# A change to a kernel

A Trainium2 kernel in raw Bass. Each change is traced through the code before it is run; then its result is given, and at the end why.

## The inputs

From the reference program:

~~~python
D_MODEL = 1024
BATCH = 1
SEQ = 1024
DEPTH = 1
DEC_BATCH = 8
DEC_SEQ = 1
PAST_LEN = 8192
PAGE_SIZE = 128
RWKV_HEAD_DIM = 64
RWKV_HEADS = D_MODEL // RWKV_HEAD_DIM
RWKV_WIDTH = RWKV_HEADS * RWKV_HEAD_DIM
LORA_DECAY = max(32, int(round(1.8 * D_MODEL ** 0.5 / 32)) * 32)
LORA_ICLR = max(32, int(round(1.8 * D_MODEL ** 0.5 / 32)) * 32)
LORA_VRES = max(32, int(round(1.3 * D_MODEL ** 0.5 / 32)) * 32)
RWKV_GN_EPS = 64e-5
GLA_HEADS = 4
GLA_KEY_WIDTH = D_MODEL // 2
GLA_VAL_WIDTH = D_MODEL
GLA_DK = GLA_KEY_WIDTH // GLA_HEADS
GLA_DV = GLA_VAL_WIDTH // GLA_HEADS
GLA_GATE_RANK = 16
GLA_GATE_NORMALIZER = 16.0
GLA_CHUNK = 64
GLA_NORM_EPS = 1e-5
FFN_HIDDEN = ((((8 * D_MODEL + 2) // 3) + 255) // 256) * 256
NORM_EPS = 1e-6
SHIFT_SIZES = (RWKV_WIDTH, RWKV_WIDTH, RWKV_WIDTH, LORA_DECAY, LORA_ICLR)
REST_SIZES = (GLA_KEY_WIDTH, GLA_KEY_WIDTH, GLA_VAL_WIDTH, GLA_GATE_RANK, D_MODEL, D_MODEL)
N_SHIFT = sum(SHIFT_SIZES)
def setup_inputs(seed: int = 0) -> dict:
    key = jax.random.key(seed)
    ks = iter(jax.random.split(key, 40))
    f32 = jnp.float32
    def nrm(shape, scale):
        return jax.random.normal(next(ks), shape, f32) * scale
    def unif(shape, lo, hi):
        return jax.random.uniform(next(ks), shape, f32, lo, hi)
    L, Lv, D = DEPTH, DEPTH - 1, D_MODEL
    return {
        'x_prompt': nrm((BATCH, SEQ, D), 1.0),
        'x_sample': nrm((DEC_BATCH, DEC_SEQ, D), 1.0),
        'state_shift': nrm((L, DEC_BATCH, D), 1.0),
        'state_wkv': nrm((L, DEC_BATCH, RWKV_HEADS, RWKV_HEAD_DIM, RWKV_HEAD_DIM), 0.05),
        'state_gla': nrm((L, DEC_BATCH, GLA_HEADS, GLA_DK, GLA_DV), 0.05),
        'norm_mix': 1.0 + nrm((L, D), 0.05),
        'w_in': nrm((L, D, N_IN), D ** -0.5),
        'mu_shift': unif((L, N_SHIFT), 0.0, 1.0),
        'rwkv_w0': unif((L, RWKV_WIDTH), -6.0, -1.0),
        'rwkv_w2': nrm((L, LORA_DECAY, RWKV_WIDTH), 0.5 * LORA_DECAY ** -0.5),
        'rwkv_a0': nrm((L, RWKV_WIDTH), 0.1),
        'rwkv_a2': nrm((L, LORA_ICLR, RWKV_WIDTH), 0.5 * LORA_ICLR ** -0.5),
        'rwkv_k_k': 0.85 + nrm((L, RWKV_WIDTH), 0.05),
        'rwkv_k_a': 1.0 + nrm((L, RWKV_WIDTH), 0.05),
        'rwkv_r_k': nrm((L, RWKV_HEADS, RWKV_HEAD_DIM), 0.1),
        'rwkv_lnx_g': 1.0 + nrm((L, RWKV_WIDTH), 0.05),
        'rwkv_lnx_b': nrm((L, RWKV_WIDTH), 0.01),
        'vres_w1': nrm((Lv, D, LORA_VRES), D ** -0.5),
        'vres_mu': unif((Lv, LORA_VRES), 0.0, 1.0),
        'vres_w2': nrm((Lv, LORA_VRES, RWKV_WIDTH), 0.5 * LORA_VRES ** -0.5),
        'vres_v0': nrm((Lv, RWKV_WIDTH), 0.1),
        'gla_a2': nrm((L, GLA_GATE_RANK, GLA_KEY_WIDTH), GLA_GATE_RANK ** -0.5),
        'gla_ab': nrm((L, GLA_KEY_WIDTH), 0.01),
        'gla_norm_g': 1.0 + nrm((L, GLA_DV), 0.05),
        'w_o': nrm((L, D, D), D ** -0.5),
        'norm_ffn': 1.0 + nrm((L, D), 0.05),
        'ffn_w_gu': nrm((L, D, 2 * FFN_HIDDEN), D ** -0.5),
        'ffn_w_down': nrm((L, FFN_HIDDEN, D), FFN_HIDDEN ** -0.5),
        'norm_final': 1.0 + nrm((D,), 0.05),
    }
def setup_inputs(seed=0):
    import zlib
    import numpy as np
    out = dict(_drawn_inputs(seed))
    spreads = {}
    factors = {'rwkv_lnx_b': 8.0, 'gla_ab': 8.0}
    for name, (base, spread) in spreads.items():
        noise = np.random.default_rng([zlib.crc32(name.encode()), seed]).standard_normal(out[name].shape)
        drawn = base * np.exp(spread * noise) if base else spread * noise
        out[name] = jnp.asarray(drawn.astype(out[name].dtype))
    for name, factor in factors.items():
        out[name] = (out[name] * factor).astype(out[name].dtype)
    return out
~~~

## The kernel

This version passes the check below. Parts that the changes do not touch are left out, as marked.

~~~python
from contextlib import ExitStack
import concourse.bass as bass
from concourse import mybir
F32 = mybir.dt.float32
F32R = mybir.dt.float32r
I32 = mybir.dt.int32
ACT = mybir.ActivationFunctionType
ALU = mybir.AluOpType
AX_X = mybir.AxisListType.X
P = 128
D = 1024
KT = D // P
T = 1024
NS = 8
TS = T + NS
XC = T + 2 * NS
HD = 64
NP = D // P
CR = 64
NC = T // CR
GH = 4
DK = 128
DV = 256
VT = DV // P
CG = 128
NG = T // CG
F = 2816
FT = F // P
NORM_EPS = 1e-6
GN_EPS = 64e-5
GLA_EPS = 1e-5
GATE_NORM = 16.0
HALF_DECAY = 0.5 * float(2.718281828459045) ** -0.5
XB = [(0, 348), (348, 346), (694, 346)]
XT = [(0, 348), (348, 346), (694, 338)]
TB = [(0, 344), (344, 344), (688, 344)]
PB = [(0, 342), (342, 342), (684, 340)]
LEVELS = [2, 4, 8, 16, 32]
C_ONES, C_BONES, C_ID, C_IDS, C_NIDS = 0, 128, 256, 384, 448
C_MG, C_MK, C_ML, C_M2, C_M2T, C_OFF = 512, 640, 768, 832, 896, 960
C_MGB = C_OFF + 64 * len(LEVELS)
C_OFFB = C_MGB + 128
C_RR = C_OFFB + 128 * len(LEVELS)
C_RG = C_RR + T
C_CAUSAL = C_RG + T
C_DELTA = C_CAUSAL + 128
C_EPS = C_DELTA + NS
NCONST = C_EPS + 3
(P_MUR, P_MUK, P_MUV, P_W0, P_A0, P_KK, P_KA, P_RK, P_LNG, P_LNB) = range(10)
P_CMUR, P_CMUK, P_CMUV, P_HW0, P_HA0, P_CKA = range(10, 16)
NPAR = 16
W_R, W_K, W_V, W_G = 0, 1024, 2048, 3072
W_LORA = 4096
WP = 4224
G_Q, G_K, G_V, G_B = 0, 1024, 2048, 4096
WG = 6144
def hybrid_step(nc, xT, prevT, gains, consts, w_lo, w_glo, mu_lo, w_gla, w_gla2, glapar, w_pair, par,
                gla_s, wkv_s, w_o, w_gu, w_d, yT, shT, wkvp, glap, wkvs, glas):
    with ExitStack() as ctx:
        def rounded(name, off, n):
            with ExitStack() as below:
                if off:
                    below.enter_context(nc.sbuf_tensor(name + "_below", [P, off], F32))
                return below.enter_context(nc.sbuf_tensor(name, [P, n], F32R))
        A0 = 24832 + NCONST + 3 * KT
        A0 += -A0 % 8
        WOUT, WFFN = A0 + 8264, 24832 + C_BONES
        MGHR = [rounded(f"merged_high{kt}", kt * TS, TS) for kt in range(KT)]
        MGLR = [rounded(f"merged_low{kt}", 8320 + kt * TS, TS) for kt in range(KT)]
        WOHR = [rounded(f"wo_high{j}", WOUT + 1024 * j, D) for j in range(2)]
        WOLR = [rounded(f"wo_low{j}", WOUT + 2048 + 1024 * j, D) for j in range(2)]
        XHR = MGHR
        XLR = [rounded(f"x_low{kt}", 8256 + kt * TS, TS) for kt in range(KT)]
        WGHR = [rounded(f"gate_up_high{q}", WFFN + 2048 * q, D) for q in range(2)]
        WGLR = [rounded(f"gate_up_low{q}", WFFN + 2048 * q + 1024, D) for q in range(2)]
        arena = ctx.enter_context(nc.sbuf_tensor("arena", [P, 53200], F32))
        bank = [ctx.enter_context(nc.psum_tensor(f"bank{n}", [P, 512], F32)) for n in range(8)]
        def sem(name):
            return ctx.enter_context(nc.semaphore(name))
        def at(off, *dims):
            n = 1
            for d in dims:
                n *= d
            assert off + n <= 53200
            v = arena[:, off:off + n]
            if len(dims) == 1:
                return v
            names = "abcd"[:len(dims)]
            return v.rearrange("p (" + " ".join(names) + ") -> p " + " ".join(names),
                               **{names[j]: dims[j] for j in range(1, len(dims))})
        XN = at(0, KT, XC)
        MG = at(8320, KT, TS)
        WB = at(16576, WG)
        PAR = at(22720, NP, NPAR)
        MULO = at(22880, 2)
        GPAR = at(22882, GH + VT)
        CUR = at(22890, 24)
        GCUR = at(22914, 1)
        LO = at(22920, XC)
        SMALL = 23960
        CON = at(24832, NCONST)
        ONES = CON[:, C_ONES:C_ONES + 128]
        BONES = CON[:, C_BONES:C_BONES + 128]
        IDF = CON[:, C_ID:C_ID + 128]
        IDS = CON[:, C_IDS:C_IDS + 64]
        NIDS = CON[:, C_NIDS:C_NIDS + 64]
        GAINS = at(24832 + NCONST, 3, KT)
        EPS = [CON[:, C_EPS + j:C_EPS + j + 1] for j in range(3)]
        N_SQ = [at(A0 + 1032 * j, TS) for j in range(2)]
        N_RS = at(A0 + 2064, TS)
        N_WLO = at(A0 + 3096, KT, 128)
        N_T0 = at(A0 + 4120, 1 + XC)
        N_WGLO = at(A0 + 5168, KT, 16)
        o = A0
        def take(n):
            nonlocal o
            s = o
            o += n + (-n % 8)
            return s
        GLO = at(take(XC), XC)
        E0 = at(take(TS), TS)
        LA = at(take(TS), TS)
        GB = at(take(T), T)
        EPG = at(take(T), T)
        EMG = at(take(T), T)
        GK_ = at(take(TS), TS)
        GQ_ = at(take(TS), TS)
        TGB = at(take(2 * TS), VT, TS)
        VTM = at(take(9 * DV), 9, DV)
        ATT = at(take(T), NG, CG)
        KTM = at(take(T), NG, CG)
        OG = at(take(2 * TS), VT, TS)
        SP = [at(take(DV), DV) for _ in range(2)]
        SF = at(take(DV), DV)
        GSQ = at(take(2 * TS), VT, TS)
        GS0 = at(take(NS * DV), NS, DV)
        VEXP = at(take(NS * DV), NS, DV)
        GKS = at(take(128), 128)
        GA2 = at(take(128), 128)
        GDM = at(take(NG), NG)
        GDE = at(take(NG), NG)
        GF = at(take(NG), NG)
        GAS = at(take(NS), NS)
# ... lines 144 to 147 left out
        X_ = at(t0ofs, NC, CR)
        kofs = take(TS)
        K = at(kofs, TS)
        R = at(take(TS), TS)
        V = at(take(TS), TS)
        aofs = take(TS)
        A = at(aofs, TS)
        BE = at(aofs, T)
        PPB = [at(aofs + 1024 * j, 8, 2 * CR) for j in range(2)]
        KE = at(take(T), T)
        ldofs = take(TS)
        LD = at(ldofs, TS)
        B = at(ldofs, T)
        PP = at(ldofs, NC, CR)
        KP = at(take(TS), TS)
        KP_END = o
        EM = at(take(TS), TS)
        epofs = take(NC * 65)
        EP = at(epofs, NC, 65)
        GTB = [at(epofs, 8, 2 * CR), at(16576 + WP, 8, 2 * CR)]
        RK = at(take(TS), TS)
        TG = at(take(TS), TS)
        O = at(take(T), T)
        AR = at(take(2 * T), NC, 2, CR)
        GT = at(take(T), NC, CR)
        AK = at(take(2 * T), NC, 2, CR)
        Y = at(take(T), NC, CR)
        YB = [at(take(T), 8, 2 * CR), CON[:, C_RG:C_RG + T].rearrange("p (a b) -> p a b", b=2 * CR)]
        VTT = at(take(T), NC, CR)
        KTT = at(take(T), NC, CR)
        BTT = at(take(T), NC, CR)
        SS = [at(take(HD), HD) for _ in range(2)]
        SD = at(take(HD), HD)
        RH = at(take(HD), HD)
        U = at(take(HD), HD)
        DC = at(take(NC), NC)
        LNP = at(take(2), 2)
        pair_end = o
        assert max(gla_end, pair_end) <= 53200, (gla_end, pair_end)
        Q_R, Q_KP, Q_V, Q_KK, Q_KA, Q_W = range(6)
        SV = at(SMALL, 6, NP, NS)
        SB = at(SMALL + 384, NP, NS)
        STG = at(SMALL + 448, NP, NS)
        SO = at(SMALL + 512, NP, NS)
        SM_END = SMALL + 576
# ... lines 193 to 197 left out
        QQ = at(s_, 6, HD)
        SA = at(s_ + 384, HD)
        OO = at(s_ + 448, HD)
        ST = at(s_ + 512, 8)
        O2 = at(s_ + 520, 2 * HD)
        OSQ = at(s_ + 648, HD)
        assert s_ + 712 <= 22720 and KP_END >= A0 + 8192
        MGH = at(0, KT, TS)
        assert KP_END == WOUT
        f_ = WOUT
        WOH = [at(f_ + 1024 * j, KT, 128) for j in range(2)]
        WOL = [at(f_ + 2048 + 1024 * j, KT, 128) for j in range(2)]
        F_SQ = [at(A0 + TS * kt, TS) for kt in range(KT)]
        F_RS = at(f_ + 4096, TS)
        XH = at(0, KT, TS)
        XL = at(8256, KT, TS)
        H = at(16576, KT, TS)
        w_ = WFFN
        WGH = [at(w_ + 2048 * j, KT, 128) for j in range(2)]
        WGL = [at(w_ + 2048 * j + 1024, KT, 128) for j in range(2)]
        assert C_BONES + 4096 <= C_EPS and C_ONES + 128 <= C_BONES
        f0 = A0
        ACTV = at(f0, FT, TS)
        assert f0 + FT * TS <= 53200, f0
        KH = FT // 2
        WD0 = [at(w_ + 2048 * j, KH, 128) for j in range(2)]
        WD = [at(8320 + 4096, FT, 128), at(8320, FT, 128)]
        Y_SQ = [at(TS * kt, TS) for kt in range(KT)]
        Y_RS = at(WFFN, TS)
# ... lines 227 to 229 left out
        out_of = [sem(f"bank{b}_evacuated") for b in range(3)]
# ... lines 231 to 277 left out
        gram_in = sem("gram_inputs_ready")
# ... lines 279 to 281 left out
        gram_ready = sem("gram_ready")
# ... lines 283 to 288 left out
        s_done, s_ready, s_scaled = sem("state_update_done"), sem("state_ready"), sem("state_scaled")
        o_done, o_ready = sem("pair_out_done"), sem("pair_out_ready")
# ... lines 291 to 313 left out
        J_NORM, J_LO, J_GLO = 1, 2, 3
        J_GLA, PER_GLA = 3, 6
        J_PAIR, PER_PAIR = J_GLA + GH * PER_GLA, 10
        J_WO = J_PAIR + NP * PER_PAIR
        J_N2 = J_WO + KT + 1
        J_FFN = J_N2
        J_DOWN = J_FFN + 2 * FT
        J_N3 = J_DOWN + KT + 1
        SLOTS = 3 * NC
        PRODUCTS = [(job, b, kt, n) for job, n in (("W", 1), ("A", 1), ("K", KT), ("R", KT), ("N", 1), ("V", KT))
                    for b in range(3) for kt in range(n)]
        def slot(m):
            return m * (SLOTS - 2) // len(PRODUCTS)
        ends = {(job, b): slot(m) for m, (job, b, kt, n) in enumerate(PRODUCTS) if kt == n - 1}
        JOB = {"W": 1, "A": 2, "K": 3, "R": 4, "N": 5, "V": 6}
        def base(i):
            return J_PAIR if isinstance(i, int) and i == 0 else i * PER_PAIR + (J_PAIR - 2)
        YBANK = (7, 4)
# ... lines 332 to 392 left out
        def _(pool):
# ... lines 394 to 405 left out
            with pool.Fori(0, NP) as i:
                pool.wait_ge(s_ready, i * (NC + 1) + (NC + 1))
                pool.nop(nofuse=True)
                pool.dma_start(wkvp[i, :, :], SS[0]).then_inc(s_stored, 16)
            pool.wait_ge(sv_ready, 12)
            nc.gpsimd.tensor_tensor(S1, QQ[:, Q_V, :].unsqueeze(2).to_broadcast([P, HD, HD]),
                                    QQ[:, Q_KP, :].unsqueeze(1).to_broadcast([P, HD, HD]), ALU.mult).then_inc(pool_step, 1)
        @block.tensor
        def _(pe):
            def mm(out, lhsT, rhs, start, stop):
                return nc.tensor.matmul(out, lhsT, rhs, start=start, stop=stop)
            def gate(s, value):
                pe.wait_ge(s, value)
                pe.nop(nofuse=True)
            def project(weight, src, blocks, before):
                for b, (c0, n) in enumerate(blocks):
                    gate(out_of[b], before)
                    for kt in range(KT):
                        last = mm(bank[b][0:weight(kt).shape[1], 0:n], weight(kt), src[:, kt, c0:c0 + n],
                                  kt == 0, kt == KT - 1)
                    last.then_inc(done[b], 1)
# ... lines 427 to 513 left out
            HALVES = [slice(64 * e, 64 * e + 64) for e in range(2)]
# ... lines 515 to 534 left out
            def chunk_step(i, c, stage):
                S = SS[c % 2]
# ... lines 537 to 542 left out
                if stage == 1:
                    if c == 0:
                        gate(inv_yb, i * 24 + 24)
                    gate(rhs_ready, i * NC + (c + 1))
                    mm(bank[4][:, 0:HD], YB[c // 8][:, c % 8, :], RH, True, True).then_inc(u_done, 1)
                if stage == 2:
                    gate(u_ready, i * NC + (c + 1))
                    for r in HALVES:
                        mm(bank[5][r, 0:HD], KTT[r, c, :], VTT[r, c, :], True, False)
                        last = mm(bank[5][r, 0:HD], BTT[r, c, :], U[r, :], False, True)
                    last.then_inc(s_done, 1)
                    ob = bank[6 + c // 8]
                    cols = slice((c % 8) * CR, (c % 8 + 1) * CR)
                    for r in HALVES:
                        mm(ob[r, cols], VTT[r, c, :], AK[r, c, 1, :], True, False)
                        mm(ob[r, cols], S[r, :], AR[r, c, 1, :], False, False)
                        last = mm(ob[r, cols], U[r, :], GT[r, c, :], False, True)
                    last.then_inc(o_done, 1)
            def head_sums(src, blocks, before):
                for b, (c0, n) in enumerate(blocks):
                    gate(out_of[b], before)
                    mm(bank[b][:, 0:n], BONES, src[:, c0:c0 + n], True, True).then_inc(done[b], 1)
            def merge_gate(m, before):
                b, kt = divmod(m, KT)
                c0, n = XT[b]
                if kt == 0:
                    gate(out_of[b], before)
                last = mm(bank[b][:, 0:n], WB[:, W_G + kt * 128:W_G + kt * 128 + 128],
                          XN[:, kt, c0:c0 + n], kt == 0, kt == KT - 1)
                if kt == KT - 1:
                    last.then_inc(done[b], 1)
            def chunk_products(i, previous):
                job = base(i) + 6
                if previous:
                    gate(o_ready, (i - 1) * 2 + 2)
                    head_sums(O, PB, job)
                    job = job + 1
                gate(gram_in, i * 4 + 4)
                for n_, (src, idn) in enumerate(((V, IDS), (KE, IDS), (BE, NIDS))):
                    for hf in range(2):
                        m = 2 * n_ + hf
                        if m >= 2:
                            gate(tr_ready, i * 6 + (m - 1))
                        for c in range(8):
                            for r in HALVES:
                                last = mm(bank[6 + m % 2][r, c * CR:(c + 1) * CR],
                                          src[r, (8 * hf + c) * CR:(8 * hf + c + 1) * CR], idn[r, :], True, True)
                        last.then_inc(tr_done, 1)
                for q in range(4):
                    if q:
                        gate(gram_ready, i * 12 + 3 * q)
                    for g, src in ((3, BE), (4, KE)):
                        for c in range(4):
                            for r in HALVES:
                                cc = 4 * q + c
                                last = mm(bank[g][r, c * 128:(c + 1) * 128], src[r, cc * CR:(cc + 1) * CR],
                                          AR[r, cc, :, :].rearrange("p a t -> p (a t)"), True, True)
                        last.then_inc(gram_done, 1)
                    for c in range(4):
                        for r in HALVES:
                            cc = 4 * q + c
                            last = mm(bank[5][r, c * CR:(c + 1) * CR], AR[r, cc, 0, :],
                                      BE[r, cc * CR:(cc + 1) * CR], True, True)
                    last.then_inc(gram_done, 1)
                if previous:
                    gate(var_sq, i)
                    head_sums(EM[:, 0:T], PB, job)
                    job = job + 1
                gate(tr_ready, i * 6 + 6)
                LAST = len(LEVELS) - 1
# ... lines 613 to 665 left out
            last.then_inc(sv_done, 1)
            pe.wait_ge(o_ready, 2 * NP)
            head_sums(O, PB, J_WO - 2)
            pe.wait_ge(var_sq, NP)
# ... lines 670 to 672 left out
            def split_products(b, n, wh, wl, xh, xl, c0):
                for kt in range(KT):
                    hi = wh[:, kt * P:kt * P + P]
                    xs = [x[kt][:, c0:c0 + n] for x in (xh, xl)]
                    mm(bank[b][:, 0:n], hi, xs[0], kt == 0, False)
                    mm(bank[b][:, 0:n], hi, xs[1], False, False)
                    last = mm(bank[b][:, 0:n], wl[:, kt * P:kt * P + P], xs[0], False, kt == KT - 1)
                last.then_inc(done[b], 1)
# ... lines 681 to 687 left out
            def mean_square(sq, bufs, before):
                for kt in range(KT):
                    pe.wait_ge(sq, kt + 1)
                    for b, (c0, n) in enumerate(TB):
                        if kt == 0:
                            pe.wait_ge(out_of[b], before)
                        last = mm(bank[b][:, 0:n], ONES, bufs[kt][:, c0:c0 + n], kt == 0, kt == KT - 1)
                        if kt == KT - 1:
                            last.then_inc(done[b], 1)
# ... lines 697 to 714 left out
            def down(m, odd, loads):
                gate(wd_loaded[odd], loads)
                for b, (c0, n) in enumerate(TB):
                    gate(out_of[b], m + J_DOWN)
                    for kt in range(FT):
                        last = mm(bank[b][:, 0:n], WD[odd][:, kt, :], ACTV[:, kt, c0:c0 + n], kt == 0, kt == FT - 1)
                    last.then_inc(done[b], 1)
# ... lines 722 to 727 left out
        def _(act):
            def f(out, in_, func, bias=0.0, scale=1.0):
                return nc.scalar.activation(out, in_, func, bias=bias, scale=scale)
# ... lines 731 to 749 left out
            with act.Fori(0, GH) as h:
                j0 = h * PER_GLA + J_GLA
                act.wait_ge(g_head, h + 1)
                for b, (c0, n) in enumerate(XT):
                    act.wait_ge(done[b], j0 + 1)
                    f(E0[:, c0:c0 + n], bank[b][:, 0:n], ACT.Abs, GCUR).then_inc(g_abs, 1)
                act.wait_ge(g_abs, h * 3 + 3)
# ... lines 757 to 759 left out
                for vt in range(VT):
                    for b, (c0, n) in enumerate(XT):
                        act.wait_ge(done[b], j0 + (2 + vt))
                        f(TGB[:, vt, c0:c0 + n], bank[b][:, 0:n], ACT.Tanh, scale=0.5).then_inc(out_of[b], 1)
                act.wait_ge(g_scan, h + 1)
# ... lines 765 to 787 left out
                for b, (c0, n) in enumerate(TB):
                    act.wait_ge(done[b], j0 + 6)
                    f(E0[:, c0:c0 + n], bank[b][:, 0:n], ACT.Sqrt, EPS[2], 1.0 / DV).then_inc(out_of[b], 1)
            def first_phase(i, s):
                j0 = base(i)
                def tanh(dst, job, b, bias):
                    c0, n = XT[b]
                    act.wait_ge(done[b], j0 + JOB[job])
                    f(dst[:, c0:c0 + n], bank[b][:, 0:n], ACT.Tanh, CUR[:, bias:bias + 1], 0.5).then_inc(out_of[b], 1)
                def mix(job, b, mu):
                    c0, n = XB[b]
                    act.wait_ge(done[b], j0 + JOB[job])
                    if job != "K" and b == 0:
                        act.wait_ge(out_of[2], j0 + (4 if job == "V" else 3))
                    f(T0[:, 1 + c0:1 + c0 + n], bank[b][:, 0:n], ACT.Copy, scale=CUR[:, mu:mu + 1]).then_inc(mu_ready, 1)
                def squares_of_k():
                    act.wait_ge(out_of[2], j0 + 3)
                    f(EM, K, ACT.Square, scale=CUR[:, P_KK:P_KK + 1]).then_inc(ksq, 1)
                def root(b):
                    c0, n = TB[b]
                    act.wait_ge(done[b], j0 + JOB["N"])
                    f(EM[:, c0:c0 + n], bank[b][:, 0:n], ACT.Sqrt).then_inc(out_of[b], 1)
                def decays():
                    act.wait_ge(ldr, i + 1)
                    f(EP[:, :, 1:65], B.rearrange("p (c t) -> p c t", t=CR), ACT.Exp).then_inc(ept, 1)
                    f(SV[:, Q_W, i, :], LD[:, T:TS], ACT.Exp).then_inc(ept, 1)
                def inverse_decays():
                    act.wait_ge(kk_ready, i + 1)
                    f(EM[:, 0:T], B, ACT.Exp, scale=-1.0).then_inc(ept, 1)
                for b in range(3):
                    if s == ends["W", b] + 1:
                        tanh(LD, "W", b, P_HW0)
                    if s == ends["A", b] + 1:
                        tanh(A, "A", b, P_HA0)
                    for job, mu in (("K", P_MUK), ("R", P_MUR), ("V", P_MUV)):
                        if s == ends[job, b] + 1:
                            mix(job, b, mu)
                    if s == ends["N", b] + 1:
                        root(b)
                if s == ends["A", 2] + 3:
                    decays()
                if s == ends["K", 2] + 2:
                    squares_of_k()
                if s == SLOTS:
                    inverse_decays()
            def chunk_side(i, s):
                c = s // 3
                if s % 3 == 0:
                    act.wait_ge(s_ready, i * (NC + 1) + (c + 1))
                    f(SD, SS[c % 2], ACT.Copy, scale=DC[:, c:c + 1]).then_inc(s_scaled, 1)
                if s % 3 == 2 and c % 8 == 7:
                    act.wait_ge(o_done, i * NC + (c + 1))
                    nc.scalar.copy(O[:, (c - 7) * CR:(c + 1) * CR], bank[6 + c // 8][:, :]).then_inc(o_ready, 1)
            def norm_square(i, job):
                act.wait_ge(out_of[2], job)
                f(EM[:, 0:T], O, ACT.Square).then_inc(var_sq, 1)
            def norm_root(i, job):
                for b, (c0, n) in enumerate(PB):
                    act.wait_ge(done[b], job)
                    f(EM[:, c0:c0 + n], bank[b][:, 0:n], ACT.Sqrt, EPS[1], 1.0 / HD).then_inc(out_of[b], 1)
            def second_phase(i, previous):
                job = base(i) + 6
                act.wait_ge(gram_in, i * 4 + 4)
                for n_, dst in enumerate((VTT, KTT, BTT)):
                    for hf in range(2):
                        m = 2 * n_ + hf
                        act.wait_ge(tr_done, i * 6 + (m + 1))
                        nc.scalar.copy(dst[:, 8 * hf:8 * hf + 8, :].rearrange("p a b -> p (a b)"),
                                       bank[6 + m % 2][:, :]).then_inc(tr_ready, 1)
                if previous:
                    norm_square(i, job + 1)
                    norm_root(i, job + 2)
                    job = job + 2
                for lv in range(len(LEVELS) + 1):
                    for hf in range(2):
                        act.wait_ge(inv_yr, i * 11 + (1 if lv == 0 else 2 * lv + hf))
                        for e in range(2):
                            r = slice(64 * e, 64 * e + 64)
                            nc.scalar.copy(YB[hf][r, :, r], Y[r, 8 * hf:8 * hf + 8, :]).then_inc(inv_yb, 1)
                    for b, (c0, n) in enumerate(XT):
                        if lv != (3, 4, 4)[b]:
                            continue
                        if previous and b == 0:
                            act.wait_ge(merged, i)
                        act.wait_ge(done[b], job + 1)
                        f(TG[:, c0:c0 + n], bank[b][:, 0:n], ACT.Tanh, scale=0.5).then_inc(out_of[b], 1)
            act.wait_ge(p_start, 1)
            for s in range(SLOTS + 1):
                first_phase(0, s)
            second_phase(0, False)
            with act.Fori(1, NP) as i:
                act.wait_ge(p_start, i + 1)
                for s in range(SLOTS):
                    chunk_side(i - 1, s)
                    first_phase(i, s)
                first_phase(i, SLOTS)
                second_phase(i, True)
            for s in range(SLOTS):
                chunk_side(NP - 1, s)
            act.wait_ge(sv_done, 1)
            for g in range(3):
                for q in range(2):
                    for e in range(2):
                        nc.scalar.copy(QQ[64 * e:64 * e + 64, 2 * g + q, :],
                                       bank[3][64 * q:64 * q + 64, g * P + 64 * e:g * P + 64 * e + 64]).then_inc(sv_ready, 1)
# ... lines 893 to 901 left out
            def wo_high(m):
                act.wait_ge(wo_loaded[m % 2], 16 * (m // 2 + 1))
                nc.scalar.copy(WOHR[m % 2][:, :], WOL[m % 2].rearrange("p k n -> p (k n)")).then_inc(wo_hi, 1)
# ... lines 905 to 909 left out
            def squares(bufs, ready, job, kt):
                act.wait_ge(out_of[2], job + kt + 1)
                f(bufs[kt], H[:, kt, :], ACT.Square).then_inc(ready, 1)
            def inverse_roots(dst, job):
                for b, (c0, n) in enumerate(TB):
                    act.wait_ge(done[b], job)
                    f(dst[:, c0:c0 + n], bank[b][:, 0:n], ACT.Ln, EPS[0], 1.0 / D).then_inc(out_of[b], 1)
                for b, (c0, n) in enumerate(TB):
                    act.wait_ge(out_of[b], job)
                    f(dst[:, c0:c0 + n], dst[:, c0:c0 + n], ACT.Exp, scale=-0.5).then_inc(rs_ready, 1)
            for kt in range(KT):
                if kt + 2 < KT:
# ... lines 922 to 924 left out
            def gate_up_high(ft, q):
                act.wait_ge(gu_loaded[q], ft * 16 + 16)
                nc.scalar.copy(WGHR[q][:, :], WGL[q].rearrange("p k n -> p (k n)")).then_inc(gu_hi, 1)
            def silu(ft):
                for b, (c0, n) in enumerate(TB):
                    act.wait_ge(done[b], ft * 2 + (J_FFN + 1))
                    f(ACTV[:, ft, c0:c0 + n], bank[b][:, 0:n], ACT.Silu).then_inc(out_of[b], 1)
# ... lines 932 to 946 left out
        def _(dve):
            V_ = nc.vector
            steps = [0]
            def step(ins):
                ins.then_inc(v_step, 1)
                steps[0] += 1
                dve.wait_ge(v_step, steps[0])
            def loop_step(i, per):
                base, n = steps[0], [0]
                def inner(ins):
                    ins.then_inc(v_step, 1)
                    n[0] += 1
                    dve.wait_ge(v_step, i * per + (base + n[0]))
                def end(passes):
                    assert n[0] == per, n[0]
                    steps[0] = base + per * passes
                return inner, end
            def over(a, n):
                return a.unsqueeze(1).to_broadcast([a.shape[0], n, a.shape[1]])
            def each(a, n):
                return a.unsqueeze(2).to_broadcast([a.shape[0], a.shape[1], n])
# ... lines 968 to 977 left out
            for kt in range(KT):
                V_.scalar_tensor_tensor(XN[:, kt, 0:TS], XN[:, kt, 0:TS], GAINS[:, 0, kt:kt + 1], N_RS,
                                        ALU.mult, ALU.mult).then_inc(xn_ready, 1)
            def shift(dst, t0, rest, ready, job):
                for b, (c0, n) in enumerate(XB):
                    dve.wait_ge(mu_ready, ready(b))
                    m = min(n, T - c0)
                    ins = V_.scalar_tensor_tensor(dst[:, c0:c0 + m], bank[b][:, 0:m], rest, t0[:, c0:c0 + m],
                                                  ALU.mult, ALU.add)
                    if b == 2:
                        ins = V_.scalar_tensor_tensor(dst[:, T:TS], bank[b][:, T - c0:TS - c0], rest,
                                                      t0[:, 1 + TS:1 + XC], ALU.mult, ALU.add)
                    ins.then_inc(out_of[b], 1)
# ... lines 991 to 997 left out
            with dve.Fori(0, GH) as h:
# ... lines 999 to 1003 left out
                for b, (c0, n) in enumerate(XT):
                    dve.wait_ge(g_abs, h * 3 + (b + 1))
                    V_.tensor_scalar(LA[:, c0:c0 + n], bank[b][:, 0:n], GCUR, 0.0, ALU.add, ALU.min).then_inc(out_of[b], 1)
                dve.wait_ge(out_of[2], j0 + 1)
                dve.wait_ge(g_ln, h + 1)
                st(V_.tensor_tensor(LA, LA, E0, ALU.subtract))
# ... lines 1010 to 1017 left out
                for b, (c0, n) in enumerate(XT):
                    dve.wait_ge(done[b], j0 + 4)
                    m = min(n, T - c0)
                    ins = V_.tensor_tensor(GK_[:, c0:c0 + m], bank[b][:, 0:m], EMG[:, c0:c0 + m], ALU.mult)
# ... lines 1022 to 1024 left out
                for b, (c0, n) in enumerate(XT):
                    dve.wait_ge(done[b], j0 + 5)
                    m = min(n, T - c0)
                    ins = V_.scalar_tensor_tensor(GQ_[:, c0:c0 + m], bank[b][:, 0:m], DK ** -0.5, EPG[:, c0:c0 + m],
# ... lines 1029 to 1054 left out
                for b in range(3):
                    dve.wait_ge(out_of[b], j0 + 6)
                st(V_.reciprocal(E0, E0))
                for vt in range(VT):
# ... lines 1059 to 1066 left out
            def par1(j):
                return CUR[:, j:j + 1]
            def first_phase(i, s, st):
                j0 = base(i)
                mu0 = i * 9 + 3
                def log_decay():
                    for b in range(3):
                        dve.wait_ge(out_of[b], j0 + 1)
                    st(V_.tensor_scalar(LD, LD, -HALF_DECAY, -HALF_DECAY, ALU.mult, ALU.add))
                    V_.tensor_tensor_scan(B, CON[:, C_RR:C_RR + T], B, 0.0, ALU.mult, ALU.add).then_inc(ldr, 1)
                def rate():
                    for b in range(3):
                        dve.wait_ge(out_of[b], j0 + 2)
                    st(V_.tensor_scalar(A, A, 0.5, 0.5, ALU.mult, ALU.add))
                    st(V_.tensor_scalar(KP, A, par1(P_KA), par1(P_CKA), ALU.mult, ALU.add))
                def shift_block(dst, job, b, rest):
                    c0, n = XB[b]
                    dve.wait_ge(mu_ready, mu0 + (3 * "KRV".index(job) + b + 1))
                    m = min(n, T - c0)
                    ins = V_.scalar_tensor_tensor(dst[:, c0:c0 + m], bank[b][:, 0:m], par1(rest), T0[:, c0:c0 + m],
                                                  ALU.mult, ALU.add)
                    if b == 2:
                        ins = V_.scalar_tensor_tensor(dst[:, T:TS], bank[b][:, T - c0:TS - c0], par1(rest),
                                                      T0[:, 1 + TS:1 + XC], ALU.mult, ALU.add)
                    ins.then_inc(out_of[b], 1)
                def scale_k():
                    dve.wait_ge(out_of[2], j0 + 3)
                    st(V_.tensor_tensor(KP, KP, K, ALU.mult))
                def unit_k(b):
                    c0, n = TB[b]
                    dve.wait_ge(out_of[b], j0 + 5)
                    st(V_.tensor_scalar(EM[:, c0:c0 + n], EM[:, c0:c0 + n], 1e-12, None, ALU.max))
                    st(V_.reciprocal(EM[:, c0:c0 + n], EM[:, c0:c0 + n]))
                def kk():
                    V_.scalar_tensor_tensor(K, K, par1(P_KK), EM, ALU.mult, ALU.mult).then_inc(kk_ready, 1)
                    dve.wait_ge(kk_ready, i + 1)
                    st(V_.tensor_tensor(A, K, A, ALU.mult))
                def keep_samples():
                    dve.wait_ge(out_of[2], j0 + 6)
                    for q, src in ((Q_R, R), (Q_KP, KP), (Q_KK, K), (Q_KA, A), (Q_V, V)):
                        st(V_.tensor_copy(SV[:, q, i, :], src[:, T:TS]))
                def decayed_keys():
                    dve.wait_ge(ept, i * 3 + 3)
                    V_.tensor_tensor(KE, KP[:, 0:T], EM[:, 0:T], ALU.mult).then_inc(gram_in, 1)
                    V_.tensor_tensor(BE, BE, EM[:, 0:T], ALU.mult).then_inc(gram_in, 1)
                for b in range(3):
                    for dst, job, rest in ((K, "K", P_CMUK), (R, "R", P_CMUR), (V, "V", P_CMUV)):
                        if s == ends[job, b] + 1:
                            shift_block(dst, job, b, rest)
                    if s == ends["N", 2] + 2 + 3 * b:
                        unit_k(b)
                if s == ends["W", 2] + 2:
                    log_decay()
                if s == ends["A", 2] + 4:
                    rate()
                if s == ends["K", 2] + 2:
                    scale_k()
                if s == ends["N", 2] + 11:
                    kk()
                if s == SLOTS:
                    keep_samples()
                    decayed_keys()
            def chunk_side(i, s):
                c = s // 3
                if s % 3 == 0:
                    dve.wait_ge(rhs_done, i * NC + (c + 1))
                    V_.tensor_copy(RH, bank[3][:, 0:HD]).then_inc(rhs_ready, 1)
                if s % 3 == 1:
                    dve.wait_ge(u_done, i * NC + (c + 1))
                    V_.tensor_copy(U, bank[4][:, 0:HD]).then_inc(u_ready, 1)
                if s % 3 == 2:
                    dve.wait_ge(s_done, i * NC + (c + 1))
                    dve.wait_ge(s_scaled, i * NC + (c + 1))
                    V_.scalar_tensor_tensor(SS[(c + 1) % 2], bank[5][:, 0:HD], DC[:, c:c + 1], SD,
                                            ALU.mult, ALU.add).then_inc(s_ready, 1)
            def centre(i, job, st):
                st(V_.tensor_copy(LNP, PAR[:, i, P_LNG:P_LNG + 2]))
                dve.wait_ge(o_ready, i * 2 + 2)
                for b, (c0, n) in enumerate(PB):
                    dve.wait_ge(done[b], job)
                    V_.scalar_tensor_tensor(O[:, c0:c0 + n], bank[b][:, 0:n], -1.0 / HD, O[:, c0:c0 + n],
                                            ALU.mult, ALU.add).then_inc(out_of[b], 1)
            def merge(i, job, part, st):
                if part < 3:
                    c0, n = PB[part]
                    dve.wait_ge(out_of[part], job)
                    st(V_.reciprocal(EM[:, c0:c0 + n], EM[:, c0:c0 + n]))
                    st(V_.tensor_tensor(O[:, c0:c0 + n], O[:, c0:c0 + n], EM[:, c0:c0 + n], ALU.mult))
                if part == 3:
                    st(V_.tensor_scalar(O, O, LNP[:, 0:1], LNP[:, 1:2], ALU.mult, ALU.add))
                    st(V_.tensor_tensor(O, O, RK[:, 0:T], ALU.add))
                if part == 4:
                    st(V_.scalar_tensor_tensor(O, TG[:, 0:T], 1.0, O, ALU.add, ALU.mult))
                    st(V_.tensor_copy(STG[:, i, :], TG[:, T:TS]))
                    st(V_.tensor_copy(SB[:, i, :], RK[:, T:TS]))
                    V_.tensor_tensor(MG[:, i, 0:T], MG[:, i, 0:T], O, ALU.add).then_inc(merged, 1)
            def second_phase(i, previous, st):
                job = base(i) + 6
                K3 = K[:, 0:T].rearrange("p (c t) -> p c t", t=CR)
                R3 = R[:, 0:T].rearrange("p (c t) -> p c t", t=CR)
                V_.tensor_tensor(AR[:, :, 0, :], K3, EP[:, :, 0:CR], ALU.mult).then_inc(gram_in, 1)
                V_.tensor_tensor(AR[:, :, 1, :], R3, EP[:, :, 1:CR + 1], ALU.mult).then_inc(gram_in, 1)
                st(V_.tensor_copy(DC, EP[:, :, CR]))
                if previous:
                    centre(i - 1, job + 1, st)
                    job = job + 2
                for q in range(4):
                    cs = slice(4 * q, 4 * q + 4)
                    dve.wait_ge(gram_done, i * 12 + (3 * q + 1))
                    g4 = bank[3][:, :].rearrange("p (c a t) -> p c a t", a=2, t=CR)
                    V_.tensor_tensor(GTB[q // 2][:, 4 * (q % 2):4 * (q % 2) + 4, :].rearrange("p c (h t) -> p c h t", t=CR),
                                     g4[:, :, 0:1, :].to_broadcast([P, 4, 2, CR]),
                                     over(CON[:, C_MGB:C_MGB + 2 * CR], 4).rearrange("p c (h t) -> p c h t", t=CR),
                                     ALU.mult)
                    V_.tensor_tensor(Y[:, cs, :], g4[:, :, 0, :], over(CON[:, C_M2T:C_M2T + CR], 4), ALU.mult)
                    V_.tensor_tensor(GT[:, cs, :], g4[:, :, 1, :], over(CON[:, C_MG + CR:C_MG + 2 * CR], 4),
                                     ALU.mult).then_inc(gram_ready, 1)
                    dve.wait_ge(gram_done, i * 12 + (3 * q + 2))
                    V_.tensor_tensor(AK[:, cs, :, :].rearrange("p c a t -> p c (a t)"),
                                     bank[4][:, :].rearrange("p (c t) -> p c t", t=2 * CR),
                                     over(CON[:, C_MK:C_MK + 2 * CR], 4), ALU.mult).then_inc(gram_ready, 1)
                    dve.wait_ge(gram_done, i * 12 + (3 * q + 3))
                    V_.tensor_tensor(X_[:, cs, :], bank[5][:, 0:4 * CR].rearrange("p (c t) -> p c t", t=CR),
                                     over(CON[:, C_M2:C_M2 + CR], 4), ALU.mult).then_inc(gram_ready, 1)
                dve.wait_ge(gram_ready, i * 12 + 12)
                V_.tensor_tensor(X_, over(IDS, NC), X_, ALU.subtract).then_inc(inv_xr, 1)
                V_.tensor_tensor(Y, over(IDS, NC), Y, ALU.subtract).then_inc(inv_yr, 1)
                for lv in range(len(LEVELS)):
                    for hf in range(2):
# ... lines 1196 to 1205 left out
                    for hf in range(2):
# ... lines 1207 to 1213 left out
                        V_.tensor_tensor(Y[:, cs, :], Y[:, cs, :],
                                         bank[YBANK[hf]][:, :].rearrange("p (c t) -> p c t", t=CR),
                                         ALU.subtract).then_inc(inv_yr, 1)
                        if previous:
                            merge(i - 1, job, 2 * lv + hf, st)
                    if lv == 2:
                        V_.scalar_tensor_tensor(RK, R, par1(P_RK), KP, ALU.mult, ALU.mult).then_inc(rkr, 1)
                for b, (c0, n) in enumerate(TB):
                    dve.wait_ge(done[b], job + 2)
                    V_.tensor_tensor(RK[:, c0:c0 + n], bank[b][:, 0:n], V[:, c0:c0 + n], ALU.mult).then_inc(out_of[b], 1)
                if previous:
                    dve.wait_ge(s_stored, i * 16)
                V_.memset(SS[0], 0.0).then_inc(s_ready, 1)
            def begin(i):
                V_.memset(T0[:, 0:1], 0.0)
                V_.memset(EP[:, :, 0:1], 1.0)
                V_.tensor_copy(CUR[:, 0:NPAR], PAR[:, i, :]).then_inc(p_start, 1)
                dve.wait_ge(p_start, i + 1)
            begin(0)
            for s in range(SLOTS + 1):
                first_phase(0, s, step)
            second_phase(0, False, step)
            with dve.Fori(1, NP) as i:
                st, end = loop_step(i - 1, 29)
                begin(i)
                for s in range(SLOTS):
                    chunk_side(i - 1, s)
                    first_phase(i, s, st)
                first_phase(i, SLOTS, st)
                second_phase(i, True, st)
                end(NP - 1)
            for s in range(SLOTS):
                chunk_side(NP - 1, s)
            centre(NP - 1, J_WO - 1, step)
            for part in range(5):
                merge(NP - 1, J_WO, part, step)
            dve.wait_ge(s_stored, 16 * NP)
            dve.wait_ge(merged, NP)
# ... lines 1252 to 1258 left out
            def vec(q):
                return QQ[:, q, :]
            step(V_.tensor_tensor(S2, S0, over(vec(Q_KK), HD), ALU.mult))
            step(V_.tensor_reduce(SA, S2, AX_X, ALU.add))
            step(V_.tensor_tensor(S2, each(SA, HD), over(vec(Q_KA), HD), ALU.mult))
            step(V_.tensor_tensor(S0, S0, over(vec(Q_W), HD), ALU.mult))
            step(V_.tensor_tensor(S0, S0, S2, ALU.subtract))
            dve.wait_ge(pool_step, 1)
            V_.tensor_tensor(S0, S0, S1, ALU.add).then_inc(state_new, 1)
            dve.wait_ge(state_new, 1)
            step(V_.tensor_tensor(S2, S0, over(vec(Q_R), HD), ALU.mult))
            step(V_.tensor_reduce(OO, S2, AX_X, ALU.add))
            step(V_.tensor_reduce(ST[:, 0:1], OO, AX_X, ALU.add))
# ... lines 1272 to 1289 left out
            def wo_low(m):
                dve.wait_ge(wo_hi, m + 1)
                V_.tensor_tensor(WOLR[m % 2][:, :], WOL[m % 2].rearrange("p k n -> p (k n)"), WOHR[m % 2][:, :].bitcast(F32), ALU.subtract).then_inc(wo_lo, 1)
# ... lines 1293 to 1301 left out
            def gate_up_low(job, q):
                dve.wait_ge(gu_hi, job + 1)
                V_.tensor_tensor(WGLR[q][:, :], WGL[q].rearrange("p k n -> p (k n)"), WGHR[q][:, :].bitcast(F32), ALU.subtract).then_inc(gu_lo, 1)
            def up(ft):
                for b, (c0, n) in enumerate(TB):
                    dve.wait_ge(out_of[b], ft * 2 + (J_FFN + 1))
                    dve.wait_ge(done[b], ft * 2 + (J_FFN + 2))
                    V_.tensor_tensor(ACTV[:, ft, c0:c0 + n], bank[b][:, 0:n], ACTV[:, ft, c0:c0 + n],
                                     ALU.mult).then_inc(out_of[b], 1)
# ... lines 1311 to 1333 left out
def constants():
# ... lines 1335 to 1348 left out
    c[:, C_MGB:C_MGB + 128] = head & np.tile(strict, (1, 2))
# ... lines 1350 to 1354 left out
    for n, m in enumerate(LEVELS):
        off = (t[:, None] // (2 * m) == j[None] // (2 * m)) & (t[:, None] // m > j[None] // m)
        c[:, C_OFF + 64 * n:C_OFF + 64 * n + 64] = off
        c[:, C_OFFB + 128 * n:C_OFFB + 128 * n + 128] = head & np.tile(off, (1, 2))
# ... lines 1359 to 1364 left out
def kernel(**inputs):
# ... lines 1366 to 1369 left out
    def chans(x):
        return x.T.reshape(KT, P, -1)
    def tiles(w, c0, n):
        return w[:, c0:c0 + n].reshape(-1, P, n).transpose(1, 0, 2).reshape(P, -1)
# ... lines 1374 to 1409 left out
    args = [nc.dram_tensor("in_" + k, v.shape, F32, kind="ExternalInput").ap() for k, v in ins.items()]
    args += [nc.dram_tensor("out_" + k, s, F32, kind="ExternalOutput").ap() for k, s in outs.items()]
# ... lines 1412 to 1423 left out
~~~

## The check

Each version is built for the chip and then run in the instruction-level simulator with its race detector on. The run must end, and the outputs must be finite and agree with the reference within bounds. A version can fail by a data race, a semaphore race, a deadlock, NaN or inf, wrong values, a read of memory that it has not written, or a refusal by the build. The simulator fills memory that was never written with NaN and refuses most reads of bytes that still belong to an earlier tile.

## Change 1, to the kernel above

~~~diff
--- before.py
+++ after.py
@@ -573,12 +573,15 @@
                     last.then_inc(done[b], 1)
             def chunk_products(i, previous):
                 job = base(i) + 6
-                if previous:
-                    gate(o_ready, (i - 1) * 2 + 2)
-                    head_sums(O, PB, job)
-                    job = job + 1
-                gate(gram_in, i * 4 + 4)
-                for n_, (src, idn) in enumerate(((V, IDS), (KE, IDS), (BE, NIDS))):
+                gate(gram_in, i * 4 + 2)
+                for n_, (src, idn) in enumerate(((KE, IDS), (BE, NIDS), (V, IDS))):
+                    if n_ == 1 and previous:
+                        gate(o_ready, (i - 1) * 2 + 2)
+                        head_sums(O, PB, job)
+                        job = job + 1
+                    if n_ == 2:
+                        for b in range(3):
+                            gate(out_of[b], base(i) + JOB["V"])
                     for hf in range(2):
                         m = 2 * n_ + hf
                         if m >= 2:
@@ -588,16 +591,19 @@
                                 last = mm(bank[6 + m % 2][r, c * CR:(c + 1) * CR],
                                           src[r, (8 * hf + c) * CR:(8 * hf + c + 1) * CR], idn[r, :], True, True)
                         last.then_inc(tr_done, 1)
+                gate(gram_in, i * 4 + 4)
                 for q in range(4):
-                    if q:
-                        gate(gram_ready, i * 12 + 3 * q)
                     for g, src in ((3, BE), (4, KE)):
+                        if q:
+                            gate(gram_ready, i * 12 + (3 * q + g - 5))
                         for c in range(4):
                             for r in HALVES:
                                 cc = 4 * q + c
                                 last = mm(bank[g][r, c * 128:(c + 1) * 128], src[r, cc * CR:(cc + 1) * CR],
                                           AR[r, cc, :, :].rearrange("p a t -> p (a t)"), True, True)
                         last.then_inc(gram_done, 1)
+                    if q:
+                        gate(gram_ready, i * 12 + 3 * q)
                     for c in range(4):
                         for r in HALVES:
                             cc = 4 * q + c
@@ -828,7 +834,7 @@
                     decays()
                 if s == ends["K", 2] + 2:
                     squares_of_k()
-                if s == SLOTS:
+                if s == ends["N", 2] + 10:
                     inverse_decays()
             def chunk_side(i, s):
                 c = s // 3
@@ -847,8 +853,7 @@
                     f(EM[:, c0:c0 + n], bank[b][:, 0:n], ACT.Sqrt, EPS[1], 1.0 / HD).then_inc(out_of[b], 1)
             def second_phase(i, previous):
                 job = base(i) + 6
-                act.wait_ge(gram_in, i * 4 + 4)
-                for n_, dst in enumerate((VTT, KTT, BTT)):
+                for n_, dst in enumerate((KTT, BTT, VTT)):
                     for hf in range(2):
                         m = 2 * n_ + hf
                         act.wait_ge(tr_done, i * 6 + (m + 1))
@@ -872,7 +877,7 @@
                         act.wait_ge(done[b], job + 1)
                         f(TG[:, c0:c0 + n], bank[b][:, 0:n], ACT.Tanh, scale=0.5).then_inc(out_of[b], 1)
             act.wait_ge(p_start, 1)
-            for s in range(SLOTS + 1):
+            for s in range(SLOTS):
                 first_phase(0, s)
             second_phase(0, False)
             with act.Fori(1, NP) as i:
@@ -880,7 +885,6 @@
                 for s in range(SLOTS):
                     chunk_side(i - 1, s)
                     first_phase(i, s)
-                first_phase(i, SLOTS)
                 second_phase(i, True)
             for s in range(SLOTS):
                 chunk_side(NP - 1, s)
@@ -1101,10 +1105,6 @@
                     V_.scalar_tensor_tensor(K, K, par1(P_KK), EM, ALU.mult, ALU.mult).then_inc(kk_ready, 1)
                     dve.wait_ge(kk_ready, i + 1)
                     st(V_.tensor_tensor(A, K, A, ALU.mult))
-                def keep_samples():
-                    dve.wait_ge(out_of[2], j0 + 6)
-                    for q, src in ((Q_R, R), (Q_KP, KP), (Q_KK, K), (Q_KA, A), (Q_V, V)):
-                        st(V_.tensor_copy(SV[:, q, i, :], src[:, T:TS]))
                 def decayed_keys():
                     dve.wait_ge(ept, i * 3 + 3)
                     V_.tensor_tensor(KE, KP[:, 0:T], EM[:, 0:T], ALU.mult).then_inc(gram_in, 1)
@@ -1121,10 +1121,9 @@
                     rate()
                 if s == ends["K", 2] + 2:
                     scale_k()
-                if s == ends["N", 2] + 11:
+                if s == ends["N", 2] + 9:
                     kk()
-                if s == SLOTS:
-                    keep_samples()
+                if s == ends["N", 2] + 12:
                     decayed_keys()
             def chunk_side(i, s):
                 c = s // 3
@@ -1162,6 +1161,9 @@
                     V_.tensor_tensor(MG[:, i, 0:T], MG[:, i, 0:T], O, ALU.add).then_inc(merged, 1)
             def second_phase(i, previous, st):
                 job = base(i) + 6
+                if previous:
+                    dve.wait_ge(o_done, i * NC)
+                    dve.wait_ge(s_ready, i * (NC + 1))
                 K3 = K[:, 0:T].rearrange("p (c t) -> p c t", t=CR)
                 R3 = R[:, 0:T].rearrange("p (c t) -> p c t", t=CR)
                 V_.tensor_tensor(AR[:, :, 0, :], K3, EP[:, :, 0:CR], ALU.mult).then_inc(gram_in, 1)
@@ -1170,6 +1172,9 @@
                 if previous:
                     centre(i - 1, job + 1, st)
                     job = job + 2
+                dve.wait_ge(out_of[2], base(i) + JOB["V"])
+                for q, src in ((Q_R, R), (Q_KP, KP), (Q_KK, K), (Q_KA, A), (Q_V, V)):
+                    st(V_.tensor_copy(SV[:, q, i, :], src[:, T:TS]))
                 for q in range(4):
                     cs = slice(4 * q, 4 * q + 4)
                     dve.wait_ge(gram_done, i * 12 + (3 * q + 1))
@@ -1230,7 +1235,7 @@
                 V_.tensor_copy(CUR[:, 0:NPAR], PAR[:, i, :]).then_inc(p_start, 1)
                 dve.wait_ge(p_start, i + 1)
             begin(0)
-            for s in range(SLOTS + 1):
+            for s in range(SLOTS):
                 first_phase(0, s, step)
             second_phase(0, False, step)
             with dve.Fori(1, NP) as i:
@@ -1239,7 +1244,6 @@
                 for s in range(SLOTS):
                     chunk_side(i - 1, s)
                     first_phase(i, s, st)
-                first_phase(i, SLOTS, st)
                 second_phase(i, True, st)
                 end(NP - 1)
             for s in range(SLOTS):
~~~

### Trace

1. The diff in order.
- PE `chunk_products`: the opening gate falls from `gram_in` 4i+4 to 4i+2. Transposes run KE, BE, V instead of V, KE, BE into banks 6/7. The `o_ready` gate and `head_sums(O)` (banks 0-2) move to `n_ == 1`. `out_of` gates are added at `n_ == 2`.
- PE gram loop: `gate(gram_in, i * 4 + 4)` now precedes it; `gram_ready` gates are split per bank 3, 4, 5.
- ACT: `inverse_decays` (EM, `ept`) moves from s == SLOTS to `ends["N", 2] + 10`; the opening `gram_in` wait goes; copies run KTT, BTT, VTT; the extra `first_phase` at SLOTS goes.
- DVE: `kk` moves to +9 and `decayed_keys` to +12; `keep_samples` moves into `second_phase` after `centre`; waits on `o_done` and `s_ready` are added there.

2. Slots. PRODUCTS has 3+3+24+24+3+24 = 81 entries and `slot(m)` = 46m//81. This gives `ends` W2 = 1, A2 = 2, K2 = 16, R2 = 30, N2 = 31 (m = 56), V2 = 45 (m = 80). `unit_k` runs at 33, 36, 39; `kk` at 40; `inverse_decays` at 41; `decayed_keys` at 43; V's last shift at 46. All lie below 48, so dropping the trip at SLOTS loses nothing.

3. Is EM still ordered? DVE's `kk` reads EM at 40 and increments `kk_ready`; ACT at 41 waits `kk_ready` i+1 before writing EM; DVE at 43 waits `ept` 3i+3, where `decays` gives two and `inverse_decays` the third. The later `norm_square` write of EM follows `tr_done` 6i+6, which PE reaches only after `gram_in` 4i+2, the BE product being the last EM reader. Closed by that chain.

4. Is `gram_in` 4i+2 met by the right increments? DVE issues KE, BE, AR half 0, AR half 1 per pair, and the Trainium skill states that VectorE is strict FIFO. Pair 0: 2 means KE and BE; pair 7: 30 likewise. The grams, which read AR, gate on 4i+4.

5. Does AR collide with the earlier pair's readers? For pair i the writes follow `dve.wait_ge(o_done, i * NC)`. Pair i-1 reaches 16(i-1)+16 = 16i only at its last output matmul, which reads AR and GT. `s_ready` 17i equals 17(i-1)+1+16. The `o_done` wait replaces what the old `ept` at SLOTS carried through ACT, whose `chunk_side` had passed `o_done`. AR is covered. Other things the old chain ordered must be checked, above all PE's reuse of banks.

6. Are R and K complete when AR reads them? `unit_k` waits `out_of[b]` j0+5 after the R shift, and `kk_ready` covers K. RAW closed.

7. Moved sample copies: R, KP, K, A, V tails. The in-place BE product covers only `at(aofs, T)`, so `A[:, T:TS]` survives until the copy; the tail aliases `PPB[1]` at aofs+1024, whose writers are in left-out lines of the inversion, and printed DVE order puts the copies before it with `st` waits. The `st` count is 1+2+1+6+1+5+1+1+11 = 29, matching `loop_step(i - 1, 29)`.

8. Gram gates. For q = 1: g = 3 waits 12i+1 (GT product, after the two other bank 3 readers), g = 4 waits 12i+2 (AK), bank 5 waits 12i+3 (X_). For q = 3: 7, 8, 9. Each count names the last reader of its bank. Sound.

9. Deadlock? PE transposes KE, then gates `o_ready` 2i, which ACT signals at slots 23 and 47 without needing later PE work. `centre` waits `done` from `head_sums`, and PE needs no DVE product past BE for that. V's gate `out_of` base+6 comes from shifts at slots up to 46, before `centre`. ACT needs only `tr_done`. No cycle appears.

10. Banks 6/7 at the KE transposes. For pair i-1 the outputs sit in `bank[6 + c // 8]`: bank 6 for c = 0..7, bank 7 for c = 8..15. ACT reads them with `nc.scalar.copy(O[...], bank[6 + c // 8][:, :]).then_inc(o_ready, 1)` at s = 23 and s = 47. Does PE await those reads before writing again? With `n_ = 0`, hf = 0 gives m = 0, bank 6; hf = 1 gives m = 1, bank 7. The `tr_ready` gate starts at m >= 2. `o_ready` is gated at `n_ == 1`, after both halves of KE.

11. Bank 6 first. The ACT copy at 23 precedes ACT's `inverse_decays` at 41 on one FIFO engine; its `ept` leads to DVE's KE and BE at 43, and `gram_in` 4i+2 leads to PE. That path orders bank 6.

12. Bank 7 next, with i = 1. ACT's copy at s = 47 waits `o_done` 16, raised by PE's last output matmul, and comes after ACT's slot 41. So `ept` = 6 and `gram_in` = 6 can both be reached before that copy starts. PE after chunk 15 passes `gate(gram_in, 6)`, writes bank 6 with 16 small matmuls, then writes bank 7. Nothing printed between the two makes PE wait for `o_ready` = 2. Before the change that gate stood ahead of every transpose. The same gap recurs for i = 2..7; pair 0 has no earlier output.

13. Could another wait close it? The gates in `chunk_step` stage 2 are only `u_ready`, and V's last projection slot is 45, earlier than slot 47. DVE's new `o_done` wait orders AR, not PE against ACT, and falls behind the `gram_in` count that PE uses. Part of `chunk_products` and the loop driver are left out, so a further gate there is not excluded, but the old explicit gate did this work. The Trainium skill says a TensorE write and a ScalarE read of one bank and quadrant at once raise `PSUM_COLLISION`, and to guard by bank. Here both use all four quadrants of bank 7. The 16 matmuls into bank 6 give ACT time, yet time is not an ordering.

14. Weighing: the moved EM, AR, sample and gram accesses close, and no cycle or count fault was found. The one open access is the m = 1 KE transpose into bank 7 against ACT's copy of outputs 8..15, from pair 1 on. If PE overtook, O would also be corrupted, but the unordered pair is met first. The forecast is a data race on bank 7, with some doubt from the left-out driver and from the head start the bank 6 matmuls give ACT.

Verdict before the run: it fails with a data race (chance of passing: 14 in 100).

### Result

The version failed with a data race.

~~~text
PsumBankConflict: PSUM bank conflict (core 0): PE WRITE(bank7) and the earlier Activation READ(bank7) both use PSUM bank 7, partitions 0-31, and nothing orders them: the earlier instruction is Activation instruction #305 and engine PE is only synchronized with Activation instructions through #302.
Prior Instruction I-4355 : ACT TensorCopy wait:S[pair_out_done]>=R[Activation_tmp_4352] out=[dt.float32@arena_set+42008:[[53200, 128], [1, 512]]] in=[dt.float32@bank7_set:[[512, 128], [1, 512]]]  update:S[pair_out_ready]++1
Current Instruction I-2083 :  PE Matmult out=[dt.float32@bank7_set:[[512, 64], [1, 64]]] in=[dt.float32@arena_set+25216:[[53200, 64], [1, 64]], dt.float32@arena_set+34784:[[53200, 64], [1, 64]]] start_tensor_calc=True stop_tensor_calc=True tile_size=(64, 64) tile_position=(0, 0) 
~~~

## Trying a fix

Step 12 found this fault. The message's Activation read of `bank7` is the copy that raises `pair_out_ready`; its PE write is the m = 1 transpose of KE. A repair can make PE wait for `o_ready` 2i before m = 1; bank 6 at m = 0 is already ordered.

~~~diff
--- before.py
+++ after.py
@@ -577,5 +577,4 @@
                 for n_, (src, idn) in enumerate(((KE, IDS), (BE, NIDS), (V, IDS))):
                     if n_ == 1 and previous:
-                        gate(o_ready, (i - 1) * 2 + 2)
                         head_sums(O, PB, job)
                         job = job + 1
@@ -585,4 +584,6 @@
                     for hf in range(2):
                         m = 2 * n_ + hf
+                        if m == 1 and previous:
+                            gate(o_ready, (i - 1) * 2 + 2)
                         if m >= 2:
                             gate(tr_ready, i * 6 + (m - 1))
~~~

The gate now precedes the first PE write to bank 7 and still covers the later read of O by `head_sums`. It asks for the same count, and ACT raises it at slots 23 and 47 after `o_done` alone, so no cycle arises. Bank 6 keeps its path through `ept` and `gram_in`. The remaining risk is a second fault hidden by the first, such as the moved sample copies or the left-out inversion lines. Chance of passing: 86 in 100.

The patched version passed the check.

The run confirms that the patched version passes; it was not run on a chip. The patch cures the fault: PE's bank 7 write now waits for ACT's read. It gives up the overlap of KE's second half with that copy and keeps the first half early. Removing the gate at `n_ == 1` loses nothing, since m = 1 waits for the same count earlier. No run tested either hunk alone. No other printed place needs mending.

## Why change 1 failed

The rule is the detector's bank rule: two engines' accesses to one PSUM bank and quadrant need an order, whatever their bytes. Before the change, `gate(o_ready, (i - 1) * 2 + 2)` stood ahead of all transposes and supplied it. On a chip (not run) an overlap would do harm: the Trainium skill's PSUM page says such a write and read raise `PSUM_COLLISION`, and colliding reads mostly return wrong data.

The trace in hindsight. Step 12 decided it, with step 11's path for bank 6.

Step 9 has two false lines. "PE needs no DVE product past BE for that" is wrong: `head_sums(O, PB, job)` gates `out_of[b]` at base(i)+6, which the V shifts meet, the last in slot 46, after BE in slot 43. "ACT needs only `tr_done`" is wrong too: ACT's `second_phase` also waits on `out_of[2]`, `done[b]`, `inv_yr` and `merged`. Neither makes a cycle. Step 5 says the last output matmul "reads AR and GT"; it reads `U` and `GT`, and AR belongs to the one before.

Step 7 leaned on left-out inversion lines, and the patched version's pass bears its conclusion out. The message settles step 13's doubt about a further gate: nothing ordered the pair.

To carry over. When a semaphore gate is moved later so that some matmuls run earlier, list each PSUM bank those matmuls write and find, for each, a remaining wait, direct or through a chain, that orders them after the earlier accesses of every other engine to that bank and quadrant. Bank 6 kept such a chain here and bank 7 did not.
